# A change to a kernel

A Trainium2 kernel in Tile for eight cores. Each change is traced through the code before it is run; then its result is given, and at the end why.

## The inputs

From the reference program:

~~~python
D_MODEL = 1024
BATCH = 1
SEQ = 1024
DEPTH = 1
POOL_GROUPS = 4
POOL_WINDOWS = (2, 4, 8, 16)
POOL_GROUP_W = 128
POOL_W = POOL_GROUPS * POOL_GROUP_W
POOL_OUT_GROUP_W = D_MODEL // POOL_GROUPS
ATTN_HEADS = 16
HEAD_DIM = 64
ATTN_W = ATTN_HEADS * HEAD_DIM
Q_BLOCK = 128
N_BRANCH = 2
IN_W = POOL_W + 3 * ATTN_W + ATTN_HEADS + N_BRANCH * D_MODEL
PEER_HEADS = 8
N_KEYS = 128
N_EXPERTS = N_KEYS * N_KEYS
PEER_HALF = 128
PEER_KEY_DIM = 2 * PEER_HALF
PEER_TOPK = 16
TOK_CHUNK = 128
N_MOD = 6
EPS = 1e-6
NEG_INF = -1e30
kernel_name = "hybrid_pool_fox_peer_adaln_block"
_drawn_inputs = setup_float32
def setup_float32(seed: int = 0) -> dict:
    key = jax.random.key(0)
    ks = jax.random.split(key, 20)
    nrm = jax.random.normal
    d = D_MODEL
    x = nrm(ks[0], (BATCH, SEQ, d), jnp.float32)
    c = nrm(ks[1], (BATCH, d), jnp.float32)
    w_mod = nrm(ks[2], (DEPTH, d, N_MOD * d), jnp.float32) * (0.5 * d ** -0.5)
    b_mod = nrm(ks[3], (DEPTH, N_MOD * d), jnp.float32) * 0.02
    norm1_g = 1.0 + 0.02 * nrm(ks[4], (DEPTH, d), jnp.float32)
    w_in = nrm(ks[5], (DEPTH, d, IN_W), jnp.float32) * d ** -0.5
    b_f = jax.random.uniform(ks[6], (DEPTH, ATTN_HEADS), jnp.float32, 1.0, 4.0)
    w_pool = nrm(ks[7], (DEPTH, POOL_GROUPS, POOL_GROUP_W, POOL_OUT_GROUP_W), jnp.float32) * POOL_GROUP_W ** -0.5
    pool_scale = 1.0 + 0.02 * nrm(ks[8], (DEPTH, d), jnp.float32)
    w_out = nrm(ks[9], (DEPTH, d, d), jnp.float32) * d ** -0.5
    norm2_g = 1.0 + 0.02 * nrm(ks[10], (DEPTH, d), jnp.float32)
    peer_w_query = nrm(ks[11], (DEPTH, d, PEER_HEADS * PEER_KEY_DIM), jnp.float32) * d ** -0.5
    peer_sub_keys = nrm(ks[12], (DEPTH, PEER_HEADS, 2, N_KEYS, PEER_HALF), jnp.float32) * PEER_HALF ** -0.5
    peer_u = nrm(ks[13], (DEPTH, N_EXPERTS, d), jnp.float32) * d ** -0.5
    peer_v = nrm(ks[14], (DEPTH, N_EXPERTS, d), jnp.float32) * PEER_HEADS ** -0.5
    final_g = 1.0 + 0.02 * nrm(ks[15], (d,), jnp.float32)
    return {"x": x, "c": c, "w_mod": w_mod, "b_mod": b_mod, "norm1_g": norm1_g,
            "w_in": w_in, "b_f": b_f, "w_pool": w_pool, "pool_scale": pool_scale,
            "w_out": w_out, "norm2_g": norm2_g, "peer_w_query": peer_w_query,
            "peer_sub_keys": peer_sub_keys, "peer_u": peer_u, "peer_v": peer_v,
            "final_g": final_g}
def setup_float32(seed=0):
    import zlib
    import numpy as np
    out = dict(_drawn_inputs(seed))
    spreads = {}
    factors = {'norm1_g': 5.014, 'pool_scale': 19.243, 'norm2_g': 31.448, 'final_g': 7.76}
    for name, (base, spread) in spreads.items():
        noise = np.random.default_rng([zlib.crc32(name.encode()), seed]).standard_normal(out[name].shape)
        drawn = base * np.exp(spread * noise) if base else spread * noise
        out[name] = __import__('jax').numpy.asarray(drawn.astype(out[name].dtype))
    for name, factor in factors.items():
        out[name] = (out[name] * factor).astype(out[name].dtype)
    return out
def setup_inputs():
    return {k: jnp.asarray(v).astype(jnp.bfloat16) for k, v in setup_float32(0).items()}
~~~

## The kernel

This version passes the check below. Parts that the changes do not touch are left out, as marked.

~~~python
import numpy as np
import ml_dtypes
import concourse.bass as bass
from concourse import mybir
from concourse.kernels.custom_comms import mesh
ALL = ("core_a", "core_b", "hbm")
G = [list(range(8))]
F32 = mybir.dt.float32
BF = mybir.dt.bfloat16
U32 = mybir.dt.uint32
AF = mybir.ActivationFunctionType
OP = mybir.AluOpType
AX = mybir.AxisListType
K = 1024
def input_shard_spec():
    return {
        "w_mod": (None, ALL, None),
        "c": (None, ALL),
        "b_f": (None, ALL),
        "w_pool": (None, ("core_a", "core_b"), None, "hbm"),
        "pool_scale": (None, ALL),
        "peer_u": (None, ALL, None),
        "peer_v": (None, ALL, None),
    }
def _tables():
    bf = ml_dtypes.bfloat16
    ident = np.eye(128, dtype=np.float32).astype(bf)
    tri = np.where(np.arange(128)[None, :] <= np.arange(128)[:, None], 0.0, -1e30).astype(bf)
    iota = np.broadcast_to(np.arange(128, dtype=np.float32), (128, 128)).astype(bf)
    ones = np.ones((128, 128), dtype=bf)
    triu = (np.arange(128)[:, None] <= np.arange(128)[None, :]).astype(np.float32).astype(bf)
    cst = np.concatenate([ident, tri, iota, ones, triu], axis=1)
    fsel = np.zeros((128, 1), dtype=np.float32)
    fsel[32] = fsel[96] = -1.0
    band = np.zeros((8, 128, 4, 128), dtype=bf)
    a, b = np.arange(128)[:, None], np.arange(128)[None, :]
    for c in range(8):
        w = 2 ** (c // 2 + 1)
# ... lines 39 to 45 left out
def kernel(tc, ins, outs):
    nc = tc.nc
    V, S, P, T, SY = nc.vector, nc.scalar, nc.gpsimd, nc.tensor, nc.sync
# ... lines 49 to 52 left out
    with tc.sbuf_pool(name="arena", bufs=1) as pool, tc.psum_pool(name="ps", bufs=1) as psp:
        def at(off_k, shape, dt, name, bufs=1):
            return pool.tile(shape, dt, name=name, tag=name, offset=int(off_k * K), bufs=bufs)
        misc = [192 * K]
        def keep(shape, dt, name):
            n = int(np.prod(shape[1:])) * mybir.dt.size(dt)
            o = misc[0]
            misc[0] += (n + 31) // 32 * 32
            return pool.tile(shape, dt, name=name, tag=name, offset=o, bufs=1)
        def psa(shape, dt, name):
            return psp.tile(shape, dt, name=name, tag="a", bufs=4)
        def psb(shape, dt, name):
            return psp.tile(shape, dt, name=name, tag="b", bufs=2)
        pid = nc.partition_id()
        epsT = keep([128, 1], F32, "epsT")
        V.memset(epsT[:], 1e-6)
        cT = keep([128, 1], BF, "cT")
        cst = keep([128, 640], BF, "cst")
        ident, tri, iota = cst[:, 0:128], cst[:, 128:256], cst[:, 256:384]
        ones, triu = cst[:, 384:512], cst[:, 512:640]
        S.dma_start(out=ident, in_=cst_d[:, 0:128])
# ... lines 74 to 77 left out
        wi = ins["w_in"][0].rearrange("(k p) e -> p k e", p=128)
        wz, wn = {}, {}
        wn["v"] = at(112, [128, 8, 130], BF, "wnv")
        wz["v"] = at(104, [128, 8, 130], BF, "wzv")
        for n, nm in enumerate(("q", "k", "u", "ga", "gb")):
            wn[nm] = at(114.25 + 2 * n, [128, 8, 128], BF, "wn" + nm)
            if n < 3:
                wz[nm] = at(106.25 + 2 * n if n < 2 else 152.25, [128, 8, 128], BF, "wz" + nm)
        xa = at(0, [128, 8, 1024], BF, "xa")
        xsrc = ins["x"][0].rearrange("(i p) d -> p i d", p=128)
        def xload(*ii):
            for i in ii:
                SY.dma_start(out=xa[:, i, :], in_=xsrc[:, i, :])
# ... lines 91 to 96 left out
        def vload(t, o, nm, n):
            S.dma_start(out=t[o:o + n, :], in_=ins[nm][0].rearrange("(k p) -> k p", p=128))
# ... lines 99 to 101 left out
        E = mybir.EngineType
        ms = tc.manual_schedule(engines={E.PE, E.Activation, E.DVE, E.Pool})
        ms.__enter__()
        warm = keep([128, 1], F32, "warm")
        S.activation(out=warm[:], in_=epsT[:], func=AF.Sqrt)
        vload(vraw2, 0, "norm2_g", 8)
        vload(vraw2, 16, "pool_scale", 1)
        S.dma_start(out=vraw2[8:16, :], in_=ins["final_g"].rearrange("(k p) -> k p", p=128))
        S.dma_start(out=bfT[:], in_=ins["b_f"][0:1, :].broadcast_to([128, 2]))
# ... lines 111 to 119 left out
            T.matmul(wps[:], lhsT=wzero[:, 0:128], rhs=wzero[:], start=True, stop=True)
        P.memset(lz[:], 0.0)
        V.memset(qz[0][64:128], 0.0)
        V.memset(qz[1][0:64], 0.0)
        def modpart(w, n, nm):
            mps = psa([128, n], F32, "mps" + nm)
            for e in range(n):
                T.matmul(mps[:, e:e + 1], lhsT=w[:, e * 128:(e + 1) * 128], rhs=cT[:], start=True, stop=True)
            msend = keep([128, n], F32, "msend" + nm)
            msi = V.tensor_copy(out=msend[:], in_=mps[:])
            every = at(145 + int(nm), [128, 8, n], F32, "mev" + nm)
            mesh.tile_mesh_allgather_device(tc, every[:], msend[:], "R p f -> S p R f", replica_groups=G)
            return msi, every
        mod = keep([128, 48], F32, "mod")
        vecs = keep([128, 56], F32, "vecs")
        vecs2 = keep([128, 17], F32, "vecs2")
        def modsum(every, e0, n):
            m = mod[:, e0:e0 + n]
            V.tensor_reduce(out=m, in_=every[:].rearrange("p r f -> p f r"), axis=AX.X, op=OP.add)
            V.tensor_tensor(out=m, in0=m, in1=vecs[:, 8 + e0:8 + e0 + n], op=OP.add)
        msi, every1 = modpart(wm, 16, "1")
        P.memset(qz[0][64:65], 1.0)
        P.memset(qz[0][96:97], 1.0)
        P.memset(qz[1][0:1], 1.0)
        P.memset(qz[1][32:33], 1.0)
        sh1, sc1, gt1 = mod[:, 0:8], mod[:, 8:16], mod[:, 16:24]
        sh2, sc2, gt2 = mod[:, 24:32], mod[:, 32:40], mod[:, 40:48]
        fsel = keep([128, 1], F32, "fsel")
        band = at(145, [128, 4, 128], BF, "band")
        wpool = keep([128, 128], BF, "wpool")
        skr = at(56, [128, 16, 128], BF, "skr")
        urs = [pool.tile([128, 1024], BF, name="ur", tag="ur", offset=64 * K, bufs=8) for j in range(8)]
        usrc = ins["peer_u"][0].rearrange("(j p) d -> p j d", p=128)
        def wload(nm, base):
            SY.dma_start(out=wn[nm][:], in_=wi[:, :, bass.ds(base, 128)])
        with tc.issue_after(msi.ins):
            wload("q", pid * 128 + 512)
            wload("k", pid * 128 + 1536)
            xload(4, 5, 6, 7)
            wload("u", (pid // 2) * 128)
            SY.dma_start(out=wm2[:], in_=ins["w_mod"][0, :, 2048:6144])
            SY.dma_start(out=fsel[:], in_=fsel_d[:, :])
            SY.dma_start(out=band[:], in_=band_d[bass.ds(pid, 1), :, :, :].rearrange("o p n f -> (o p) n f"))
            wload("ga", pid * 128 + 3600)
            wload("gb", pid * 128 + 4624)
            SY.dma_start(out=wpool[:], in_=ins["w_pool"][0, 0])
            SY.dma_start(out=cst[:, 128:640], in_=cst_d[:, 128:640])
        def late_loads():
            for t in [skr] + urs:
                V.memset((t[0:1, 0, 0:1] if len(t.shape) == 3 else t[0:1, 0:1]), 0.0)
            SY.dma_start(out=skr[:], in_=ins["peer_sub_keys"][0].rearrange("h s n c -> n (h s) c"))
            for j in range(8):
                SY.dma_start(out=urs[j][:], in_=ins["peer_u"][0, j * 128:(j + 1) * 128, :])
        ss = keep([128, 8], F32, "ss")
        rs_ = keep([128, 8], F32, "rs_")
        rsb = keep([128, 2, 8], BF, "rsb")
        rB = at(28, [128, 1024], F32, "rB")
        hA = at(32, [128, 8, 1024], BF, "hA")
        def xtr(i, e):
            t = (psb if i in (4, 5) else psa)([128, 8, 128], BF, "xps")
            for k in range(8):
                T.transpose(t[:, k, :], xa[:, i, k * 128:(k + 1) * 128], ident)
            (S.copy if e == "S" else V.tensor_copy)(out=hA[:, :, i * 128:(i + 1) * 128], in_=t[:])
        def tr2(t, q, k, src):
            for g in range(2):
                hs = slice(64 * g, 64 * g + 64)
                T.transpose(t[:, g, q, k, :], src[hs, :], ident[hs, hs])
        def xtr2(i0, e0, e1):
            t = psb([128, 2, 2, 8, 64], BF, "xps2")
            for q in range(2):
                for k in range(8):
                    tr2(t, q, k, xa[:, i0 + q, k * 128:(k + 1) * 128])
            for q, e in enumerate((e0, e1)):
                o = hA[:, :, (i0 + q) * 128:(i0 + q + 1) * 128].rearrange("p k (g e) -> p g k e", g=2)
                (S.copy if e == "S" else V.tensor_copy)(out=o, in_=t[:, :, q])
        def jkt():
            return at(184, [128, 1024], BF, "jk", bufs=2)
        def gram(i):
            t = psb([128, 128], F32, "gram")
            for k in range(8):
                h = hA[:, k, i * 128:(i + 1) * 128]
                T.matmul(t[:], lhsT=h, rhs=h, start=(k == 0), stop=(k == 7))
            V.scalar_tensor_tensor(out=jkt()[:, 0:128], in0=t[:], scalar=1.0, in1=ident, op0=OP.mult, op1=OP.mult,
                                   accum_out=ss[:, i:i + 1])
        def square(i, e):
            if e == "S":
                S.activation(out=jkt()[:], in_=xa[:, i, :], func=AF.Square, accum_out=ss[:, i:i + 1])
            else:
                V.scalar_tensor_tensor(out=jkt()[:], in0=xa[:, i, :], scalar=1.0, in1=xa[:, i, :], op0=OP.mult,
                                       op1=OP.mult, accum_out=ss[:, i:i + 1])
        def rstd(hf):
            hs = slice(4 * hf, 4 * hf + 4)
            S.activation(out=rs_[:, hs], in_=ss[:, hs], func=AF.Sqrt, bias=epsT[:], scale=1.0 / 1024)
            V.reciprocal(out=rs_[:, hs], in_=rs_[:, hs])
            V.tensor_copy(out=rsb[:, 0, hs], in_=rs_[:, hs])
            V.tensor_tensor(out=rsb[:, 1, hs], in0=rs_[:, hs], in1=rsb[:, 0, hs], op=OP.subtract)
        def rbc(hf):
            t = psa([128, 512], F32, "rbp")
            for i in range(4):
                for s_ in range(2):
                    T.matmul(t[:, i * 128:(i + 1) * 128],
                             lhsT=rsb[:, s_, 4 * hf + i:4 * hf + i + 1].broadcast_to([128, 128]), rhs=ident,
                             start=(s_ == 0), stop=(s_ == 1))
            S.copy(out=rB[:, hf * 512:(hf + 1) * 512], in_=t[:])
        xtr(0, "V")
        xtr(1, "S")
        vps = psb([128, 74], BF, "vps")
        T.transpose(vps[:, 0:56], vraw[:], ident[0:56, 0:56])
        V.tensor_copy(out=vecs[:], in_=vps[:, 0:56])
        xtr(2, "S")
        gram(0)
        gram(1)
        modsum(every1, 0, 16)
        g1s = keep([128, 8], F32, "g1s")
        V.scalar_tensor_tensor(out=g1s[:], in0=sc1, scalar=1.0, in1=vecs[:, 0:8], op0=OP.add, op1=OP.mult)
        sh1b = keep([128, 2, 8], BF, "sh1b")
        V.tensor_copy(out=sh1b[:, 0], in_=sh1)
        V.tensor_tensor(out=sh1b[:, 1], in0=sh1, in1=sh1b[:, 0], op=OP.subtract)
        def wscale(nm, eng, k0=0, k1=8):
            n = wn[nm].shape[2]
            eng.tensor_tensor(out=wz[nm][:, k0:k1], in0=wn[nm][:, k0:k1],
                              in1=g1s[:, k0:k1].unsqueeze(2).broadcast_to([128, k1 - k0, n]), op=OP.mult)
        def wscale3(nm):
            for k in range(8):
                o, i_, g = wz[nm][:, k], wn[nm][:, k], g1s[:, k:k + 1]
                if k < 4:
                    V.tensor_scalar(out=o, in0=i_, scalar1=g, scalar2=None, op0=OP.mult)
                elif k < 6:
                    S.activation(out=o, in_=i_, func=AF.Copy, scale=g)
            wscale(nm, P, 6, 8)
        wscale3("v")
        vB = keep([128, 130], F32, "vB")
        bqp = keep([128, 3], F32, "bqp")
        def vbias():
            t = psa([128, 130], F32, "vbp")
            for k in range(8):
                for s_ in range(2):
                    T.matmul(t[:], lhsT=sh1b[:, s_, k:k + 1].broadcast_to([128, 128]), rhs=wn["v"][:, k, :],
                             start=(k == 0 and s_ == 0), stop=(k == 7 and s_ == 1))
            V.tensor_copy(out=vB[:], in_=t[:])
            V.tensor_tensor(out=vB[:, 128:130], in0=vB[:, 128:130], in1=bfT[:], op=OP.add)
        def cbias(n, nm, c):
            t = psa([128, 1], F32, "cbp")
            for k in range(8):
                for s_ in range(2):
                    T.matmul(t[:], lhsT=wn[nm][:, k, :], rhs=sh1b[:, s_, k:k + 1],
                             start=(k == 0 and s_ == 0), stop=(k == 7 and s_ == 1))
            V.tensor_scalar(out=bqp[:, n:n + 1], in0=t[:], scalar1=c, scalar2=None, op0=OP.mult)
        ps05 = keep([128, 1], F32, "ps05")
        def zmm(w, hf, name):
            t = psa([128, 512], F32, name)
            for k in range(8):
                T.matmul(t[:], lhsT=w[:, k, 0:128], rhs=hA[:, k, hf * 512:(hf + 1) * 512],
                         start=(k == 0), stop=(k == 7))
            return t
        def tk(ap, hf):
            return ap[:, hf * 512:(hf + 1) * 512]
        pl = at(48, [128, 1024], BF, "pl")
        yaG = at(52, [128, 1024], F32, "yaG")
        tgb = at(149.25, [128, 1024], BF, "tgb")
        zvt = at(176, [128, 8, 130], F32, "zvt")
        zvp = {}
        def zv_mm(i0, n):
            t = psa([128, 3, 130], F32, "zv")
            for i in range(n):
                for k in range(8):
                    T.matmul(t[:, i, :], lhsT=hA[:, k, (i0 + i) * 128:(i0 + i + 1) * 128], rhs=wz["v"][:, k, :],
                             start=(k == 0), stop=(k == 7))
                zvp[i0 + i] = t[:, i, :]
        def zv_out(i0, n):
            for i in range(i0, i0 + n):
                V.scalar_tensor_tensor(out=zvt[:, i, :], in0=zvp[i], scalar=rs_[:, i:i + 1], in1=vB[:],
                                       op0=OP.mult, op1=OP.add)
        def vcopy(hf):
            hs = slice(4 * hf, 4 * hf + 4)
            P.tensor_copy(out=vz[:, hs, :], in_=zvt[:, hs, 0:128])
        def zu_mm(t, tiles):
            for i in tiles:
                for k in range(8):
                    T.matmul(t[:, i % 4, :], lhsT=hA[:, k, i * 128:(i + 1) * 128], rhs=wz["u"][:, k, :],
                             start=(k == 0), stop=(k == 7))
        def zu_hi(hf, t):
            for i in range(4):
                j = 4 * hf + i
                S.activation(out=ut[:, 0, j, :], in_=t[:, i, :], func=AF.Copy, scale=rs_[:, j:j + 1])
        def zu_lo(hf, t):
            for i in range(4):
                j = 4 * hf + i
                V.scalar_tensor_tensor(out=ut[:, 1, j, :], in0=t[:, i, :], scalar=rs_[:, j:j + 1], in1=ut[:, 0, j, :],
                                       op0=OP.mult, op1=OP.subtract)
        zqp = {}
        def zq_mm(hf):
            zqp[hf] = zmm(wz["q"], hf, "zq")
        def zq_out(hf):
            t = zqp[hf]
            z = at(16, [128, 512], F32, "zt", bufs=2)
            V.scalar_tensor_tensor(out=z[:], in0=t[:], scalar=0.125, in1=tk(rB, hf), op0=OP.mult, op1=OP.mult)
            for a in range(2):
                hs = slice(64 * a, 64 * a + 64)
                S.activation(out=tk(qz[a][hs], hf), in_=z[hs], func=AF.Identity, bias=bqp[hs, 0:1])
        def zk(hf):
            t = zmm(wz["k"], hf, "zk")
            V.tensor_tensor(out=tk(kz[0][0:64], hf), in0=t[0:64], in1=tk(rB[0:64], hf), op=OP.mult)
            V.tensor_tensor(out=tk(kz[1][64:128], hf), in0=t[64:128], in1=tk(rB[64:128], hf), op=OP.mult)
        def zqk(hf):
            zq_mm(hf)
            zq_out(hf)
            zk(hf)
        def pooling(hf):
            t = psa([128, 4, 128], F32, "pool")
            for i in range(4 * hf, 4 * hf + 4):
                if i:
                    terms = [(0, i, 0, 128), (1, i, 0, 128), (0, i - 1, 1, 16), (1, i - 1, 1, 16)]
                else:
                    terms = [(0, 0, 2, 128), (0, 0, 3, 128), (1, 0, 2, 128)]
                for n, (s_, ti, b, w) in enumerate(terms):
                    T.matmul(t[:, i % 4, 0:w], lhsT=ut[:, s_, ti, :], rhs=band[:, b, 0:w], start=(n == 0),
                             stop=(n == len(terms) - 1))
            (S.copy if hf else V.tensor_copy)(out=tk(pl, hf), in_=t[:].rearrange("p i t -> p (i t)"))
        fx = keep([128, 2, 8, 2], F32, "fx")
        fe = keep([128, 8, 2], F32, "fe")
        zm = keep([128, 8, 2], F32, "zm")
        fb = keep([128, 2, 2, 8, 2], BF, "fb")
        def forget0():
            zf = zvt[:, :, 128:130]
            V.tensor_scalar(out=zm[:], in0=zf, scalar1=0.0, scalar2=None, op0=OP.min)
            V.scalar_tensor_tensor(out=fe[:], in0=zm[:], scalar=2.0, in1=zf, op0=OP.mult, op1=OP.subtract)
            S.activation(out=fe[:], in_=fe[:], func=AF.Exp)
            S.activation(out=fe[:], in_=fe[:], func=AF.Ln, bias=1.0)
        def forget1():
            V.tensor_tensor(out=fx[:, 0], in0=fe[:], in1=zm[:], op=OP.subtract)
            for a in range(2):
                V.tensor_tensor_scan(out=fx[:, 1, :, a], data0=ones[:, 0:8], data1=fx[:, 0, :, a], initial=0.0,
                                     op0=OP.mult, op1=OP.add)
            V.tensor_tensor(out=fx[:, 1], in0=fx[:, 1], in1=fx[:, 0], op=OP.subtract)
            V.tensor_copy(out=fb[:, 0], in_=fx[:])
            V.tensor_tensor(out=fb[:, 1], in0=fx[:], in1=fb[:, 0], op=OP.subtract)
            for s_ in range(2):
                for a in range(2):
                    c0 = 64 * (1 - a)
                    for c1 in (c0, c0 + 32):
                        V.tensor_copy(out=lz[:, s_, :, :, c1], in_=fb[:, s_, :, :, a])
        fps, fhi = [], at(172, [128, 1024], BF, "fhi")
        def frows_mm():
            fps.append(psb([128, 1024], F32, "fps"))
            for i in range(8):
                for n, (s_, kd) in enumerate(((0, 0), (0, 1), (1, 0), (1, 1))):
                    T.matmul(fps[0][:, i * 128:(i + 1) * 128], lhsT=lz[:, s_, kd, i, :], rhs=(ones if kd else triu),
                             start=(n == 0), stop=(n == 3))
        def frows_hi():
            for hf in range(2):
                S.copy(out=tk(fhi, hf), in_=tk(fps[0], hf))
        def frows_kz():
            for hf in range(2):
                for a in range(2):
                    hs = slice(64 - 64 * a, 128 - 64 * a)
                    V.scalar_tensor_tensor(out=tk(kz[a][hs], hf), in0=tk(fhi[hs], hf), scalar=fsel[hs, 0:1],
                                           in1=tk(fps[0][hs], hf), op0=OP.mult, op1=OP.add)
        def gate_out(n, hf, t):
            z = at(16, [128, 512], F32, "zt", bufs=2)
            V.tensor_tensor(out=z[:], in0=t[:], in1=tk(rB, hf), op=OP.mult)
            c = 1 if n == "ga" else 2
            S.activation(out=tk((yaG if n == "ga" else tgb)[:], hf), in_=z[:], func=AF.Tanh, scale=0.5,
                         bias=bqp[:, c:c + 1])
        def gate(n, hf):
            gate_out(n, hf, zmm(wz[n], hf, "z" + n))
        def yap(hf):
            cs = slice(hf * 512, (hf + 1) * 512)
            t2 = psa([128, 512], F32, "yap")
            T.matmul(t2[:], lhsT=wpool[:], rhs=pl[:, cs], start=True, stop=True)
            t2s = at(141 + 2 * hf, [128, 512], F32, "t2s%d" % hf)
            S.activation(out=t2s[:], in_=t2[:], func=AF.Copy, scale=ps05[:])
            V.scalar_tensor_tensor(out=yaG[:, cs], in0=yaG[:, cs], scalar=1.0, in1=t2s[:], op0=OP.add, op1=OP.mult)
        square(2, "S")
        square(3, "S")
        rstd(0)
        vbias()
        xtr(3, "V")
        zv_mm(0, 3)
        zv_mm(3, 1)
        cbias(0, "q", 0.125)
        wscale3("q")
        zv_out(0, 4)
        vcopy(0)
        zq_mm(0)
        rbc(0)
        wscale3("k")
        square(4, "S")
        zq_out(0)
        square(5, "S")
        square(6, "V")
        zk(0)
        square(7, "S")
        xtr2(4, "V", "V")
        xtr2(6, "S", "S")
        rstd(1)
        wscale("u", P)
        vps2 = psa([128, 18], BF, "vps2")
        T.transpose(vps2[:, 0:17], vraw2[:], ident[0:17, 0:17])
        V.tensor_copy(out=vecs2[:], in_=vps2[:, 0:17])
        V.tensor_scalar(out=ps05[:], in0=vecs2[:, 16:17], scalar1=0.5, scalar2=None, op0=OP.mult)
        zv_mm(4, 3)
        zv_out(4, 3)
        zv_mm(7, 1)
        zv_out(7, 1)
        S.activation(out=warm[:], in_=hA[:, 7, 1023:1024], func=AF.Exp, scale=0.0)
        rbc(1)
        forget0()
        msi2, every2 = modpart(wm2, 32, "2")
        late_loads()
        vcopy(1)
        for n, nm in enumerate(("ga", "gb")):
            wz[nm] = at(2 * n, [128, 8, 128], BF, "wz" + nm)
            wscale(nm, P)
        xT = keep([128, 8, 128], BF, "xT")
        P.tensor_copy(out=xT[:], in_=hA[:, :, bass.ds(pid * 128, 128)])
        forget1()
        zqk(1)
        frows_mm()
        frows_hi()
        S.activation(out=warm[:], in_=warm[:], func=AF.Exp, scale=0.0)
        cbias(1, "ga", 0.5)
        cbias(2, "gb", 0.5)
        frows_kz()
        zu0 = psa([128, 4, 128], F32, "zu")
        zu_mm(zu0, range(4))
        zu_hi(0, zu0)
        wout = at(176, [128, 8, 1024], BF, "wout")
        SY.dma_start(out=wout[:], in_=ins["w_out"][0].rearrange("(k p) e -> p k e", p=128))
        wqs = []
        for c4 in range(4):
            wqs.append(at(80 + 8 * c4, [128, 2, 2048], BF, "wq%d" % c4))
            SY.dma_start(out=wqs[c4][:],
                         in_=ins["peer_w_query"][0, c4 * 256:(c4 + 1) * 256, :].rearrange("(k p) e -> p k e", p=128))
        urs += [at(112 + 2 * j if j < 6 else 48 + 2 * j, [128, 1024], BF, "ur%d" % (j + 8)) for j in range(8)]
        for j in range(8, 16):
            SY.dma_start(out=urs[j][:], in_=usrc[:, j, :])
        ysend = at(50, [128, 8, 128], BF, "ysend")
        units = [(i, a) for i in range(7, -1, -1) for a in range(2)]
        pend, ybs = [], {}
        sps_, st_, p_, ptp_, pt_ = {}, {}, {}, {}, {}
        def s_mm(n):
            i, a = units[n]
            L = (i + 1) * 128
            D = L - 128
            sps = sps_[n] = psb([128, 1024], F32, "sps")
            for o in range(0, D, 512):
                w = min(512, D - o)
                T.matmul(sps[:, o:o + w], lhsT=qz[a][:, D:L], rhs=kz[a][:, o:o + w], start=True, stop=True)
            T.matmul(sps[:, D:L], lhsT=qz[a][:, D:L], rhs=kz[a][:, D:L], start=True, stop=False)
            T.matmul(sps[:, D:L], lhsT=ident, rhs=tri, start=False, stop=True)
        def s_max(n):
            L = (units[n][0] + 1) * 128
            st = st_[n] = pool.tile([128, 4], F32, name="st", tag="st", offset=(174 * K), bufs=6)
            V.tensor_reduce(out=st[:, 0:1], in_=sps_[n][:, 0:L], axis=AX.X, op=OP.max, negate=True)
        def s_exp(n):
            L = (units[n][0] + 1) * 128
            p = p_[n] = at(162.25, [128, 1024], BF, "p", bufs=4)
            S.activation(out=p[:, 0:L], in_=sps_[n][:, 0:L], func=AF.Exp, bias=st_[n][:, 0:1],
                         accum_out=st_[n][:, 1:2])
        def s_norm(n):
            L = (units[n][0] + 1) * 128
            st, p = st_[n], p_[n]
            V.reciprocal(out=st[:, 2:3], in_=st[:, 1:2])
            P.tensor_scalar(out=p[:, 0:L], in0=p[:, 0:L], scalar1=st[:, 2:3], scalar2=0.5, op0=OP.mult, op1=OP.mult)
        def p_tr(n):
            i, a = units[n]
            ptp = psa([128, 8, 128], BF, "ptp")
            for j in range(i + 1):
                T.transpose(ptp[:, j, :], p_[n][:, j * 128:(j + 1) * 128], ident)
            pt = pt_[n] = at(154.25, [128, 8, 128], BF, "pt", bufs=4)
            (V.tensor_copy if a else S.copy)(out=pt[:, 0:i + 1, :], in_=ptp[:, 0:i + 1, :])
        def p_v(n):
            i = units[n][0]
            ybs[i] = psa([128, 128], F32, "ybp")
            for j in range(i + 1):
                for a in range(2):
                    hs = slice(64 * a, 64 * a + 64)
                    T.matmul(ybs[i][hs, :], lhsT=vz[:, j, hs], rhs=pt_[n - 1 + a][:, j, :], start=(j == 0), stop=(j == i))
        def y_out(i):
            cs = slice(i * 128, i * 128 + 128)
            yt = at(151.25, [128, 128], F32, "yt", bufs=2)
            V.scalar_tensor_tensor(out=yt[:], in0=tgb[:, cs], scalar=1.0, in1=ybs[i][:], op0=OP.add, op1=OP.mult)
            P.tensor_tensor(out=ysend[:, i, :], in0=yaG[:, cs], in1=yt[:], op=OP.add)
        gz = {}
        def gate_mm(nm, hf, k0):
            if k0 == 0:
                gz[nm] = psa([128, 512], F32, "z" + nm)
            for k in range(k0, k0 + 2):
                T.matmul(gz[nm][:], lhsT=wz[nm][:, k, 0:128], rhs=hA[:, k, hf * 512:(hf + 1) * 512], start=(k == 0),
                         stop=(k == 7))
            if k0 == 6:
                gate_out(nm, hf, gz[nm])
        zu1 = []
        def zu1_mm(i0):
            if i0 == 0:
                zu1.append(psa([128, 4, 128], F32, "zu"))
            zu_mm(zu1[0], range(4 + i0, 6 + i0))
            if i0 == 2:
                zu_hi(1, zu1[0])
        work = [lambda: zu_lo(0, zu0)] + [lambda i0=i0: zu1_mm(i0) for i0 in (0, 2)]
        work += [lambda: gate_mm("ga", 1, 0), lambda: zu_lo(1, zu1[0])]
        work += [lambda k0=k0: gate_mm("ga", 1, k0) for k0 in range(2, 8, 2)] + [lambda: pooling(1)]
        work += [lambda k0=k0: gate_mm("gb", 1, k0) for k0 in range(0, 8, 2)] + [lambda: yap(1), lambda: pooling(0)]
        work += [lambda nm=nm, k0=k0: gate_mm(nm, 0, k0) for nm in ("ga", "gb") for k0 in range(0, 8, 2)]
        work.append(lambda: yap(0))
        tps = {}
        g2s = keep([128, 8], F32, "g2s")
        def sk_mm():
            tps["sk"] = psb([128, 2, 2, 8, 64], BF, "tps")
            for b in range(16):
                tr2(tps["sk"], b // 8, b % 8, skr[:, b, :])
        def sk_out():
            skT = tps["skT"] = at(128.5, [128, 16, 128], BF, "skT")
            for q in range(2):
                V.tensor_copy(out=skT[:, 8 * q:8 * q + 8, :].rearrange("p b (g e) -> p g b e", g=2), in_=tps["sk"][:, :, q])
        def u_mm(j0, pair=False):
            if pair:
                t = [psa([128, 2, 8, 64], BF, "tpg") for g in range(2)]
            else:
                tb = psb([128, 2, 2, 8, 64], BF, "tpu")
                t = [tb[:, g] for g in range(2)]
            tps[j0] = t
            for q in range(2):
                for k in range(8):
                    for g in range(2):
                        hs = slice(64 * g, 64 * g + 64)
                        T.transpose(t[g][:, q, k, :], urs[j0 + q][hs, k * 128:(k + 1) * 128], ident[hs, hs])
        def u_out(j0, engs, gs=(0, 1)):
            o = UT[:, j0:j0 + 2].rearrange("p q k (g e) -> p g q k e", g=2)
            for g in gs:
                {"S": S.copy, "V": V.tensor_copy}[engs[g]](out=o[:, g], in_=tps[j0][g][:, :])
        def utrans(j0, engs):
            u_mm(j0)
            u_out(j0, engs)
        N = len(units)
        for n in range(N + 6):
# ... lines 557 to 571 left out
            if n == 13:
                modsum(every2, 16, 32)
                V.scalar_tensor_tensor(out=g2s[:], in0=sc2, scalar=1.0, in1=vecs2[:, 0:8], op0=OP.add, op1=OP.mult)
            if n == 16:
                sk_mm()
                S.activation(out=warm[:], in_=p_[N - 1][:, 0:1], func=AF.Sqrt, scale=0.0, bias=epsT[:])
        yrecv = keep([128, 8, 128], BF, "yrecv")
        mesh.tile_mesh_alltoall_device(tc, yrecv[:], ysend[:], replica_groups=G)
        UT = at(0, [128, 16, 8, 128], BF, "UT")
# ... lines 581 to 583 left out
        u_mm(4, True)
        wps = psa([128, 512], F32, "wps2")
        for _ in range(4):
            T.matmul(wps[:], lhsT=ident, rhs=wout[:, 7, 0:512], start=True, stop=True)
# ... lines 588 to 591 left out
        for m in range(8):
            t = psa([128, 128], F32, "prj")
            for r in range(8):
                T.matmul(t[:], lhsT=wout[:, r, m * 128:(m + 1) * 128],
                         rhs=yrecv[:, r, :], start=(r == 0), stop=(r == 7))
            V.scalar_tensor_tensor(out=x1[:, m, :], in0=t[:], scalar=gt1[:, m:m + 1], in1=xT[:, m, :],
                                   op0=OP.mult, op1=OP.add)
            S.activation(out=sq2[:, m, :], in_=x1[:, m, :], func=AF.Square)
            S.activation(out=xg[:, m, :], in_=x1[:, m, :], func=AF.Copy, scale=g2s[:, m:m + 1])
        ssp = psa([128, 128], F32, "n2ss")
        for k in range(8):
            T.matmul(ssp[:], lhsT=ones, rhs=sq2[:, k, :], start=(k == 0), stop=(k == 7))
# ... lines 604 to 607 left out
        rr2 = keep([128, 128], F32, "rr2")
        S.activation(out=rr2[:], in_=ssp[:], func=AF.Sqrt, bias=epsT[:], scale=1.0 / 1024)
        V.reciprocal(out=rr2[:], in_=rr2[:])
        h2T = keep([128, 2, 8, 64], BF, "h2T")
        for kh in range(4):
# ... lines 613 to 615 left out
        for k in range(8):
            o, i_ = h2T[:, :, k, :], xg[:, k, :].rearrange("p (h t) -> p h t", h=2)
            if k < 5:
                S.activation(out=o, in_=i_, func=AF.Identity, bias=sh2[:, k:k + 1])
            else:
                V.tensor_scalar(out=o, in0=i_, scalar1=sh2[:, k:k + 1], scalar2=None, op0=OP.add)
        u_out(8, "VV")
        u_out(6, "SS")
# ... lines 624 to 629 left out
        def qmm(b):
            t = psa([128, 4, 128], F32, "qp")
            for m in range(4):
                hp = b * 4 + m
                for k in range(8):
                    T.matmul(t[:, m, :], lhsT=wqs[k // 2][:, k % 2, hp * 128:(hp + 1) * 128], rhs=h2T[:, :, k, :],
                             start=(k == 0), stop=(k == 7))
            S.copy(out=qpT[:, b * 4:b * 4 + 4, :], in_=t[:])
        def smm(b):
            t = psa([128, 4, 128], F32, "scp")
            for m in range(4):
                hp = b * 4 + m
                T.matmul(t[:, m, :], lhsT=qpT[:, hp, :], rhs=skT[:, hp, :], start=True, stop=True)
            S.copy(out=sc[:, b * 4:b * 4 + 4, :], in_=t[:])
        for b in range(4):
# ... lines 645 to 651 left out
            if b in (1, 2):
                u_out(10 + 2 * b, "VV")
        S.activation(out=warm[:], in_=qpT[:, 15, 0:1], func=AF.Gelu, scale=0.0)
        smm(3)
        ic16 = keep([128, 16, 16], BF, "ic16")
        P.tensor_copy(out=ic16[:], in_=iota[:, 0:16].unsqueeze(2).broadcast_to([128, 16, 16]))
        io8 = at(176, [128, 128, 8], BF, "io8")
        P.tensor_copy(out=io8[:], in_=iota.unsqueeze(2).broadcast_to([128, 128, 8]))
        ms.__exit__(None, None, None)
        Vt = at(32, [128, 16, 1024], BF, "Vt")
        for q in range(4):
# ... lines 663 to 666 left out
        NEG = -3.0e38
# ... lines 668 to 675 left out
        V.tensor_copy(out=ib[:], in_=i16[:])
# ... lines 677 to 685 left out
        V.tensor_tensor(out=cd[:, :, 0:64].rearrange("p h (a b) -> p h a b", a=8),
                        in0=s1[:, :, 0:8].unsqueeze(3).broadcast_to([128, 8, 8, 8]),
                        in1=s2[:, :, 0:8].unsqueeze(2).broadcast_to([128, 8, 8, 8]), op=OP.add)
        V.tensor_tensor(out=cd[:, :, 64:72], in0=s1[:, :, 0:1].broadcast_to([128, 8, 8]), in1=s2[:, :, 8:16], op=OP.add)
        V.tensor_tensor(out=cd[:, :, 72:80], in0=s2[:, :, 0:1].broadcast_to([128, 8, 8]), in1=s1[:, :, 8:16], op=OP.add)
# ... lines 691 to 699 left out
        gm = at(160, [128, 8, 16], F32, "gm")
        V.tensor_tensor(out=gm[:], in0=gv[:], in1=gv[:, :, 0:1].broadcast_to([128, 8, 16]), op=OP.subtract)
        S.activation(out=gm[:], in_=gm[:], func=AF.Exp)
        gs = keep([128, 8], F32, "gs")
        V.tensor_reduce(out=gs[:], in_=gm[:], axis=AX.X, op=OP.add)
        V.reciprocal(out=gs[:], in_=gs[:])
        gb16 = at(166.5, [128, 128], BF, "gb16")
        V.tensor_tensor(out=gb16[:].rearrange("p (h k) -> p h k", h=8), in0=gm[:],
# ... lines 708 to 710 left out
        V.tensor_single_scalar(out=aI[:], in_=gif, scalar=3, op=OP.logical_shift_right)
        bI = at(161, [128, 128], U32, "bI")
        V.tensor_single_scalar(out=bI[:], in_=gif, scalar=7, op=OP.bitwise_and)
        pos = at(161.5, [128, 128], F32, "pos")
        V.tensor_copy(out=pos[:], in_=gif)
        m0 = at(162, [128, 128], F32, "m0")
        V.tensor_scalar(out=m0[:], in0=pos[:], scalar1=64.0, scalar2=None, op0=OP.is_lt)
        m2 = at(162.5, [128, 128], F32, "m2")
        V.tensor_scalar(out=m2[:], in0=pos[:], scalar1=72.0, scalar2=None, op0=OP.is_ge)
        af = at(163, [128, 128], F32, "af")
        V.tensor_tensor(out=af[:], in0=aI[:], in1=m0[:], op=OP.mult)
        t1 = at(163.5, [128, 128], F32, "t1")
        V.scalar_tensor_tensor(out=t1[:], in0=pos[:], scalar=-64.0, in1=m2[:], op0=OP.add, op1=OP.mult)
        ab = at(164, [128, 128], BF, "ab")
        V.tensor_tensor(out=ab[:], in0=af[:], in1=t1[:], op=OP.add)
        bf_ = at(164.25, [128, 128], F32, "bf_")
        V.tensor_tensor(out=bf_[:], in0=bI[:], in1=m0[:], op=OP.mult)
        V.tensor_tensor(out=m0[:], in0=m0[:], in1=m2[:], op=OP.add)
        V.tensor_scalar(out=m0[:], in0=m0[:], scalar1=-1.0, scalar2=1.0, op0=OP.mult, op1=OP.add)
        V.scalar_tensor_tensor(out=t1[:], in0=pos[:], scalar=-56.0, in1=m0[:], op0=OP.add, op1=OP.mult)
        bb = at(164.75, [128, 128], BF, "bb")
        V.tensor_tensor(out=bb[:], in0=bf_[:], in1=t1[:], op=OP.add)
        rank = []
        for s_, rk in ((0, ab), (1, bb)):
# ... lines 735 to 743 left out
            rank.append(iib)
        trp = psa([128, 3, 128], BF, "trp")
        T.transpose(trp[:, 0, :], rank[0][:].rearrange("p h k -> p (h k)"), ident)
        T.transpose(trp[:, 1, :], rank[1][:].rearrange("p h k -> p (h k)"), ident)
        T.transpose(trp[:, 2, :], gb16[:], ident)
        prT = keep([128, 3, 128], BF, "prT")
        V.tensor_copy(out=prT[:], in_=trp[:])
        wrecv = []
        for hf in range(2):
            ws = at(144 + 16 * hf, [128, 128, 64], BF, "ws%d" % hf)
            for t8 in range(8):
                tk0 = hf * 64 + t8 * 8
                def bc(n):
                    return prT[:, n, tk0:tk0 + 8].unsqueeze(1).broadcast_to([128, 128, 8])
# ... lines 758 to 762 left out
                for q2 in range(2):
                    wp = psa([128, 4, 128], F32, "wp")
                    for q in range(4):
                        T.matmul(wp[:, q, :], lhsT=o2[:, :, q2 * 4 + q], rhs=o1[:, :, q2 * 4 + q], start=True, stop=True)
# ... lines 767 to 773 left out
        for hf in range(2):
            for j in range(16):
                t = psb([128, 8, 64], F32, "g1")
                for k in range(8):
                    T.matmul(t[:], lhsT=UT[:, j, k, :], rhs=hall[:, :, hf, k, :],
                             start=(k == 0), stop=(k == 7))
                S.activation(out=act[:, j, hf], in_=t[:], func=AF.Gelu)
        fg = vecs2[:, 8:16]
        def bk(ap, n):
            return ap.unsqueeze(2).broadcast_to([128, 8, n])
        for hf in range(2):
# ... lines 785 to 787 left out
        def gemm2(pi, hooks={}):
            hf, o, n = pieces[pi]
            rs = at((176, 184, 188, 190)[pi], [128, 8, 8, n], BF, "rs%d" % pi)
            for m in range(8):
                if m in hooks:
                    hooks[m]()
                t = psa([128, 8, n], F32, "g2")
                for j in range(16):
                    T.matmul(t[:], lhsT=Vt[:, j, m * 128:(m + 1) * 128], rhs=act[:, j, hf, :, o:o + n],
# ... lines 797 to 802 left out
        def final(pi, ro):
# ... lines 804 to 812 left out
            def f0():
                if pi < len(pieces) - 1:
                    V.tensor_reduce(out=x2[:], in_=ro[:].rearrange("p r m t -> p m t r"), axis=AX.X, op=OP.add)
                    acc = x2
                else:
                    acc = psa([128, 8, n], F32, "rsum")
                    for r in range(8):
                        T.matmul(acc[:], lhsT=ident, rhs=ro[:, r], start=(r == 0), stop=(r == 7))
                V.tensor_tensor(out=x2[:], in0=acc[:], in1=bk(gt2, n), op=OP.mult)
                V.tensor_tensor(out=x2[:], in0=x2[:], in1=x1[:, :, t0:t0 + n], op=OP.add)
                S.activation(out=sq[:], in_=x2[:], func=AF.Square)
                V.tensor_tensor(out=xf[:], in0=x2[:], in1=bk(fg, n), op=OP.mult)
            def f1():
# ... lines 826 to 829 left out
                for m in range(8):
                    T.transpose(ops_[0:n, m, :], xf[:, m, :], ident)
                S.activation(out=rr[0:n], in_=ssp[0:n], func=AF.Sqrt, bias=epsT[0:n], scale=1.0 / 1024)
                V.reciprocal(out=rr[0:n], in_=rr[0:n])
                V.tensor_scalar(out=fo[0:n, 0:512], in0=ops_[0:n, 0:4].rearrange("p m d -> p (m d)"),
                                scalar1=rr[0:n], scalar2=None, op0=OP.mult)
                S.activation(out=fo[0:n, 512:1024], in_=ops_[0:n, 4:8].rearrange("p m d -> p (m d)"),
                             func=AF.Copy, scale=rr[0:n])
            def f2():
                mesh.tile_mesh_allgather_device(tc, fa_[0:n], fo[0:n], "R p f -> S p R f", replica_groups=G)
                SY.dma_start(out=outs[0][0].rearrange("(r p) d -> p r d", p=128)[t0:t0 + n], in_=fa_[0:n])
            return f0, f1, f2
        S.activation(out=warm[:], in_=act[:, 15, 1, 7, 63:64], func=AF.Sqrt, scale=0.0, bias=epsT[:])
        with tc.manual_schedule():
            fin = final(0, gemm2(0))
# ... lines 845 to 852 left out
~~~

## The check

Each version is built for the chip and then run in the instruction-level simulator with its race detector on. The run must end, and the outputs must be finite and agree with the reference within bounds. A version can fail by a data race, a semaphore race, a deadlock, NaN or inf, wrong values, a read of memory that it has not written, or a refusal by the build. The simulator fills memory that was never written with NaN and refuses most reads of bytes that still belong to an earlier tile. Tile gives a tile its slot at its first write; tiles of one tag take their slots in the order in which the code first writes them, while other ready work may be reordered; a deadlock over slots is found when the kernel is built.

## Change 1, to the kernel above

~~~diff
--- before.py
+++ after.py
@@ -207,10 +207,12 @@
             else:
                 V.scalar_tensor_tensor(out=jkt()[:], in0=xa[:, i, :], scalar=1.0, in1=xa[:, i, :], op0=OP.mult,
                                        op1=OP.mult, accum_out=ss[:, i:i + 1])
+        def rsq(out, in_):
+            S.activation(out=out, in_=in_, func=AF.Sqrt, bias=epsT[0:out.shape[0]], scale=1.0 / 1024)
+            V.reciprocal(out=out, in_=out)
         def rstd(hf):
             hs = slice(4 * hf, 4 * hf + 4)
-            S.activation(out=rs_[:, hs], in_=ss[:, hs], func=AF.Sqrt, bias=epsT[:], scale=1.0 / 1024)
-            V.reciprocal(out=rs_[:, hs], in_=rs_[:, hs])
+            rsq(rs_[:, hs], ss[:, hs])
             V.tensor_copy(out=rsb[:, 0, hs], in_=rs_[:, hs])
             V.tensor_tensor(out=rsb[:, 1, hs], in0=rs_[:, hs], in1=rsb[:, 0, hs], op=OP.subtract)
         def rbc(hf):
@@ -317,14 +319,12 @@
             for a in range(2):
                 hs = slice(64 * a, 64 * a + 64)
                 S.activation(out=tk(qz[a][hs], hf), in_=z[hs], func=AF.Identity, bias=bqp[hs, 0:1])
-        def zk(hf):
-            t = zmm(wz["k"], hf, "zk")
+        def zk_mm(hf):
+            zqp[2 + hf] = zmm(wz["k"], hf, "zk")
+        def zk_out(hf):
+            t = zqp[2 + hf]
             V.tensor_tensor(out=tk(kz[0][0:64], hf), in0=t[0:64], in1=tk(rB[0:64], hf), op=OP.mult)
             V.tensor_tensor(out=tk(kz[1][64:128], hf), in0=t[64:128], in1=tk(rB[64:128], hf), op=OP.mult)
-        def zqk(hf):
-            zq_mm(hf)
-            zq_out(hf)
-            zk(hf)
         def pooling(hf):
             t = psa([128, 4, 128], F32, "pool")
             for i in range(4 * hf, 4 * hf + 4):
@@ -390,15 +390,14 @@
             t2s = at(141 + 2 * hf, [128, 512], F32, "t2s%d" % hf)
             S.activation(out=t2s[:], in_=t2[:], func=AF.Copy, scale=ps05[:])
             V.scalar_tensor_tensor(out=yaG[:, cs], in0=yaG[:, cs], scalar=1.0, in1=t2s[:], op0=OP.add, op1=OP.mult)
-        square(2, "S")
-        square(3, "S")
-        rstd(0)
+        gram(2)
         vbias()
         xtr(3, "V")
         zv_mm(0, 3)
+        wscale3("q")
+        gram(3)
         zv_mm(3, 1)
-        cbias(0, "q", 0.125)
-        wscale3("q")
+        rstd(0)
         zv_out(0, 4)
         vcopy(0)
         zq_mm(0)
@@ -406,43 +405,48 @@
         wscale3("k")
         square(4, "S")
         zq_out(0)
-        square(5, "S")
-        square(6, "V")
-        zk(0)
-        square(7, "S")
         xtr2(4, "V", "V")
+        square(5, "V")
+        zk_mm(0)
+        zk_out(0)
+        square(6, "S")
+        square(7, "V")
         xtr2(6, "S", "S")
+        wscale("u", P)
+        cbias(0, "q", 0.125)
         rstd(1)
-        wscale("u", P)
+        S.activation(out=warm[:], in_=rs_[:, 7:8], func=AF.Exp, scale=0.0)
+        zv_mm(4, 2)
+        zv_out(4, 2)
+        zv_mm(6, 2)
+        zv_out(6, 2)
+        forget0()
+        zq_mm(1)
+        rbc(1)
+        zq_out(1)
+        vcopy(1)
         vps2 = psa([128, 18], BF, "vps2")
         T.transpose(vps2[:, 0:17], vraw2[:], ident[0:17, 0:17])
-        V.tensor_copy(out=vecs2[:], in_=vps2[:, 0:17])
-        V.tensor_scalar(out=ps05[:], in0=vecs2[:, 16:17], scalar1=0.5, scalar2=None, op0=OP.mult)
-        zv_mm(4, 3)
-        zv_out(4, 3)
-        zv_mm(7, 1)
-        zv_out(7, 1)
-        S.activation(out=warm[:], in_=hA[:, 7, 1023:1024], func=AF.Exp, scale=0.0)
-        rbc(1)
-        forget0()
+        V.tensor_copy(out=vecs2[:, 0:16], in_=vps2[:, 0:16])
+        V.tensor_scalar(out=ps05[:], in0=vps2[:, 16:17], scalar1=0.5, scalar2=None, op0=OP.mult)
+        zk_mm(1)
         msi2, every2 = modpart(wm2, 32, "2")
         late_loads()
-        vcopy(1)
+        forget1()
+        zk_out(1)
         for n, nm in enumerate(("ga", "gb")):
             wz[nm] = at(2 * n, [128, 8, 128], BF, "wz" + nm)
             wscale(nm, P)
         xT = keep([128, 8, 128], BF, "xT")
         P.tensor_copy(out=xT[:], in_=hA[:, :, bass.ds(pid * 128, 128)])
-        forget1()
-        zqk(1)
+        zu0 = psa([128, 4, 128], F32, "zu")
+        zu_mm(zu0, range(4))
         frows_mm()
         frows_hi()
         S.activation(out=warm[:], in_=warm[:], func=AF.Exp, scale=0.0)
         cbias(1, "ga", 0.5)
         cbias(2, "gb", 0.5)
         frows_kz()
-        zu0 = psa([128, 4, 128], F32, "zu")
-        zu_mm(zu0, range(4))
         zu_hi(0, zu0)
         wout = at(176, [128, 8, 1024], BF, "wout")
         SY.dma_start(out=wout[:], in_=ins["w_out"][0].rearrange("(k p) e -> p k e", p=128))
~~~

### Trace

1. The diff, hunk by hunk.
 - Hunk 1: new helper `rsq(out, in_)` (Sqrt on ScalarE with `epsT`, reciprocal on VectorE); `rstd` calls it on `rs_`, `ss`.
 - Hunk 2: `zk` splits into `zk_mm` (PSUM tile "zk", tag a, kept in `zqp[2 + hf]`) and `zk_out` (`kz`, `rB`); `zqk` goes.
 - Hunk 3: `square(2)`, `square(3)` become `gram(2)`, `gram(3)` (tag b, `jk`, `ss`); `wscale3("q")` moves up; `rstd(0)` moves after `zv_mm(3, 1)`; `cbias(0, "q", 0.125)` leaves this place.
 - Hunk 4: squares 5 to 7 change engines and places; `zk_mm(0)`/`zk_out(0)` follow `xtr2(4, ...)`; `cbias(0, "q", 0.125)` comes in after `wscale("u", P)`; `zv` goes 2+2; `zq_mm(1)`, `rbc(1)`, `zq_out(1)` come early; the Exp warm reads `rs_[:, 7:8]`; `vecs2` is written only in columns 0:16 and `ps05` reads `vps2`; `zk_mm(1)` precedes `modpart(wm2...)`; `zu0` precedes `frows_mm()`.

2. `rsq`. `out.shape[0]` is 128 for `rs_[:, hs]`, so the bias is `epsT[0:128]`, the same operand as before. Input `ss[:, hs]`, output in `rs_`, both fp32 in SBUF. The arithmetic is unchanged. Closed by `rsq(rs_[:, hs], ss[:, hs])`.

3. Are all eight columns of `ss` written before each `rstd`? Columns 0 and 1 come from `gram(0)`, `gram(1)`. `gram(2)` reads `hA[:, k, 256:384]`, written by `xtr(2, "S")` earlier; `gram(3)` comes after `xtr(3, "V")`. `rstd(0)` then reads 0:4. Columns 4 (S), 5 (V), 6 (S), 7 (V) come from `square`, all before `rstd(1)`. The gram diagonal is the sum of squares of a token, picked by `in1=ident`, with one PSUM operand. Closed by `accum_out=ss[:, i:i + 1]` for each i.

4. Could the tag "a" order lock up over four slots? Inside the manual schedule the engines keep code order, so it suffices that each tile's readers stand before the first write of the tile four later. New order: vbp, xps(3), zv(0), zv(3), zq(0), rbp(0), zk(0), cbp(q), zv(4), zv(6), zq(1), rbp(1), vps2, zk(1), mps2, zu0, cbp, cbp.
 - zk(0) follows zv(0), read by `zv_out(0, 4)` earlier. zv(4) follows zq(0), read in `zq_out(0)`. zv(6) follows rbp(0), read by the copy in `rbc(0)`.
 - zq(1) follows zk(0), read by `zk_out(0)`. vps2 follows zv(4), read by `zv_out(4, 2)`. zk(1) follows zv(6), read by `zv_out(6, 2)`.
 - mps2 follows zq(1), read by `zq_out(1)`. zu0 follows rbp(1). The last cbp follows zk(1), read by `zk_out(1)`, which is placed before `zu_mm(zu0, range(4))`.
 zu0 stays held until `zu_lo(0, zu0)`, the first entry of `work`; where the loop takes its entries lies in left-out lines 557 to 571. Up to the loop no cycle shows.

5. Tag "b", two slots: vps, gram(0), gram(1), gram(2), gram(3), xps2(4), xps2(6), fps. Each gram is consumed by its own VectorE line directly behind it. xps2(4) is copied by VectorE and xps2(6) by ScalarE before `frows_mm()`. The widest tile is 4 KiB, so 2 x 2 banks plus 4 x 1 banks is 8, the whole PSUM. Closed.

6. `zk_out(hf)` needs `rB` for that half. `rbc(0)` stands after `zq_mm(0)` and before `wscale3("k")`, hence before both; `rbc(1)` precedes `zq_out(1)` and `zk_out(1)`. The keys 2 and 3 of `zqp` do not collide with 0 and 1. `zk_mm(0)` reads `wz["k"]`, scaled by `wscale3("k")` earlier. Closed.

7. `vecs2` column 16 is now never written. Its former reader was `ps05`, which now takes `in0=vps2[:, 16:17]` straight from PSUM, a legal VectorE read per the Trainium skill's PSUM page. The other printed readers are `vecs2[:, 0:8]` and `vecs2[:, 8:16]`. Closed.

8. Moving `cbias(0, "q", 0.125)`: who reads what it writes, and when? Its last line is `V.tensor_scalar(out=bqp[:, n:n + 1], ...)` with n = 0, so it writes `bqp[:, 0:1]`. The reader is in `zq_out`: `S.activation(out=tk(qz[a][hs], hf), in_=z[hs], func=AF.Identity, bias=bqp[hs, 0:1])`.
 The code order after the change, with the two context lines kept: `zq_mm(0)`, `rbc(0)`, `wscale3("k")`, `square(4, "S")`, `zq_out(0)`, `xtr2(4, ...)`, `square(5, "V")`, `zk_mm(0)`, `zk_out(0)`, `square(6, "S")`, `square(7, "V")`, `xtr2(6, ...)`, `wscale("u", P)`, `cbias(0, "q", 0.125)`.
 So `zq_out(0)` reads `bqp[0:64, 0:1]` and `bqp[64:128, 0:1]` ten calls or so before the first write. In the old code `cbias(0, ...)` stood before `zq_mm(0)` and covered both halves.

9. Is there another writer of `bqp`? It is made by `bqp = keep([128, 3], F32, "bqp")`, directly after `vB`. From there to `zq_out(0)` every line is printed. No memset or DMA names it; `cbias(1, ...)` and `cbias(2, ...)` write columns 1 and 2 and come later still. `keep` hands each tile a fresh offset by advancing `misc[0]`, so no earlier `keep` tile has left bytes there under another name either. The tile has had no write at all when it is first read.

10. Could scheduling rescue it? Dependencies are drawn in the order in which the code makes the accesses, so the later write is ordered after the read, never before it. ScalarE keeps code order under `ms`. The read therefore meets unwritten bytes on every schedule. `zq_out(1)` is after `cbias(0, ...)` and is sound; only the first half, tokens 0 to 511, lacks the bias.

11. Remaining places. `xT` reads `hA` after both `xtr2` calls. `wz["ga"]` and `wz["gb"]` at 0 and 2 KiB overlay `xa`, whose last reads are `square(7, "V")` and `xtr2(6, ...)`, earlier. `wout` at 176 KiB overlays `zvt` and `jk`; `vcopy(1)` and `forget0()` read `zvt` before it. `forget1()` follows `forget0()` and precedes `frows_mm()`. `wm2` is still consumed before `late_loads()`. None of these adds a fault.

12. Weighing. The one fault found is certain: the bias read in `zq_out(0)` precedes every write of `bqp`. Were it allowed through, NaN would go into `qz` and the scores, but the read itself comes earlier, as a tile read before its first write. The forecast is a failure by a read of memory never written, met at `bias=bqp[hs, 0:1]` in `zq_out(0)`.

Verdict before the run: it reads memory that it has not written, or goes out of bounds (chance of passing: 3 in 100).

### Result

The version read memory that it had not written, or went out of bounds.

~~~text
concourse.bass_interp.WorkerFailure: Worker process crashed during simulation: 1 (exit code 1), 2 (exit code 1), 3 (exit code 1), 4 (exit code 1), 5 (exit code 1), 6 (exit code 1), 7 (exit code 1), 8 (exit code 1)
Worker 1 raised RuntimeError: Attempt to read data for sbuf tensor bqp_302 (id: 61) accessed memory that's uninitialized
(The other workers' errors are in this exception's `raised`, and on stderr.)
~~~

## Trying a fix

Steps 8 and 9 found it: the uninitialized sbuf tensor `bqp_302` (id: 61) of worker 1's message is the `bqp` that `zq_out(0)` reads as bias; the other workers crashed too. The move of `cbias(0, "q", 0.125)` is the slip, so only that line returns before `rstd(0)`.

~~~diff
--- before.py
+++ after.py
@@ -398,4 +398,5 @@
         gram(3)
         zv_mm(3, 1)
+        cbias(0, "q", 0.125)
         rstd(0)
         zv_out(0, 4)
@@ -414,5 +415,4 @@
         xtr2(6, "S", "S")
         wscale("u", P)
-        cbias(0, "q", 0.125)
         rstd(1)
         S.activation(out=warm[:], in_=rs_[:, 7:8], func=AF.Exp, scale=0.0)
~~~

Column 0 of `bqp` is now written before both `zq_out` calls, from `sh1b` and `wn["q"]`, which are already in use there. In tag "a" the bias tile follows `vbp`, zq(0) follows xps(3), rbp(0) follows zv(0), zk(0) follows zv(3) and zv(4) follows the bias tile; all those readers stand earlier. From zv(6) on the order is as traced. The left-out loop, which must release `zu0`, remains the main risk. Chance of passing: 88 in 100.

The patched version passed the check.

The patched version passed, so `bqp[:, 0:1]` is filled before both `zq_out` calls and the loop releases `zu0` in time; it was not run on a chip. The patch cures the fault. It gives up one part of the change, the later place of `cbias(0, "q", 0.125)`, whose old place between `zv_mm(3, 1)` and `zq_mm(0)` returns. The other hunks passed together; no run tested one alone.

## Why change 1 failed

The deciding rule is the check's: a version can fail by a read of memory that it has not written. Tile orders accesses as the code makes them, so a write placed later in the code cannot fill an earlier read. Before the change, `cbias(0, "q", 0.125)` stood ahead of both `zq_out` calls, which protected both halves.

On a chip (not run), the code would add whatever those SBUF bytes held to the q rows of tokens 0 to 511, so that half of q would lack its bias. That is harm, not a checker's objection alone.

The trace in hindsight. Steps 8 and 9 decided it, and both hold. Step 4 left the release of `zu0` open because the loop's lines 557 to 571 are left out. The patched version keeps `zu0` placed before `frows_mm()` and passed, so that order holds there. Its tag "a" list differs from that of step 4 only in the place of the q bias tile, which now stands before zq(0); from zv(4) on the list is the same. The pairs four places apart do change: zv(6) now follows zq(0), zq(1) follows rbp(0) and rbp(1) follows zk(0). The readers of those tiles, in `zq_out(0)`, `rbc(0)` and `zk_out(0)`, all stand earlier. No second fault showed.

To carry over. When a change moves a call that fills a small bias or scale tile, list every reader of each of its columns and check that the call still stands before the first one, including calls for the first half.
